# A change to a kernel

A Trainium2 kernel in raw Bass. Each change is traced through the code before it is run; then its result is given, and at the end why.

## The inputs

From the reference program:

~~~python
D_MODEL = 1024
BATCH = 1
SEQ = 512
DEPTH = 4
N_MIXERS = 4
EPS = 1e-6
CONV_WIDTH = 1024
CONV_K = 3
FOX_HEADS = 8
FOX_HEAD_DIM = 128
FOX_WIDTH = FOX_HEADS * FOX_HEAD_DIM
Q_BLOCK = 128
GDN_HEADS = 8
GDN_HEAD_DIM = 128
GDN_WIDTH = GDN_HEADS * GDN_HEAD_DIM
GDN_CONV_K = 4
GDN_CHUNK = 64
SWA_HEADS = 16
SWA_KV_HEADS = 4
SWA_GROUP = SWA_HEADS // SWA_KV_HEADS
SWA_HEAD_DIM = 64
SWA_WIDTH = SWA_HEADS * SWA_HEAD_DIM
SWA_KV_WIDTH = SWA_KV_HEADS * SWA_HEAD_DIM
WINDOW = 128
ROPE_THETA = 10000.0
N_CONV_LAYERS = (DEPTH + 3) // 4
N_FOX_LAYERS = (DEPTH + 2) // 4
N_GDN_LAYERS = (DEPTH + 1) // 4
N_SWA_LAYERS = DEPTH // 4
DEPTH_2 = 1
N_MEM = 256
SB_HEADS = 8
SB_HEAD_DIM = 64
SB_WIDTH = SB_HEADS * SB_HEAD_DIM
ML_HEADS = 4
ML_HEAD_DIM = 128
ML_WIDTH = ML_HEADS * ML_HEAD_DIM
ML_CONV = 4
ML_CHUNK = 128
XA_HEADS = 4
XA_HEAD_DIM = 128
XA_WIDTH = XA_HEADS * XA_HEAD_DIM
N_BRANCH = 3
D_FF = 2816
FF_CONV = 3
IN_TOTAL = sum(IN_SIZES)
_drawn_inputs = setup_inputs
def setup_inputs(seed=0):
    out = dict(first_inputs(seed))
    for name, value in second_inputs(seed + 1).items():
        if name != "x":
            out[name + "_2"] = value
    return out
def setup_inputs(seed=0):
    import zlib
    import numpy as np
    out = dict(_drawn_inputs(seed))
    spreads = {}
    factors = {'swa_sinks': 8.0,
     'g_mix_2': 4.313,
     'ml_conv_b_2': 64.0,
     'ml_b_i_2': 200.0,
     'ml_g_out_2': 34.358,
     'g_mem_2': 8.0,
     'xa_g_q_2': 8.0,
     'xa_g_k_2': 8.0,
     'g_ffn_2': 13.55,
     'ff_conv_b_2': 27.482}
    for name, (base, spread) in spreads.items():
        noise = np.random.default_rng([zlib.crc32(name.encode()), seed]).standard_normal(out[name].shape)
        drawn = base * np.exp(spread * noise) if base else spread * noise
        out[name] = __import__('jax').numpy.asarray(drawn.astype(out[name].dtype))
    for name, factor in factors.items():
        out[name] = (out[name] * factor).astype(out[name].dtype)
    return out
~~~

## The kernel

This version passes the check below. Parts that the changes do not touch are left out, as marked.

~~~python
from contextlib import ExitStack
import numpy as np
import concourse.bass as bass
from concourse import mybir
P = 128
T = 512
D = 1024
NT = T // P
ND = D // P
MEM = 256
FOX_H = GDN_H = 8
ML_H = XA_H = 4
SWA_H, SWA_KV = 16, 4
SB_H = 8
HD = 64
# ... lines 16 to 18 left out
NEG = -1e30
KU = 8
RAW, SPLIT, BANKS = 3, 3, 3
def stream():
    units, tiles = [], {}
    def tile(weight, i, kc, cols, operand, tokens=T, k0=0, tag=None):
        tiles[tag or (weight, i)] = len(tiles)
        for k in range(0, kc, KU):
            n = min(KU, kc - k)
            units.append((weight, i, k0 + k, n, cols, operand, tokens, k == 0, k + n == kc, len(tiles) - 1))
# ... lines 29 to 32 left out
        for part in (1, 2, 0, 3):
# ... lines 34 to 37 left out
        for part in range(4):
# ... lines 39 to 43 left out
        for part in range(4):
# ... lines 45 to 57 left out
        for part in range(4):
            tile("w_ml", part * ML_H + h, ND, P, "xw4")
    for j in range(SB_H // 2):
        for part in range(3):
# ... lines 62 to 81 left out
UNITS, TILES = stream()
LAST_UNIT = {u[9]: n for n, u in enumerate(UNITS)}
WEIGHTS = {u[0]: None for u in UNITS}
# ... lines 85 to 89 left out
for _n, _k in COL_NAMES:
    COL[_n] = sum(k for _, k in COL_NAMES[:len(COL)])
NCOL = sum(k for _, k in COL_NAMES)
ROW_NAMES = ["fox_b_f", "gdn_a_log", "gdn_dt_bias", "ml_b_i_2", "ml_b_f_2"]
SM = {"fox": 0, "swa": 32, "xa": 48}
SCORES = {"fox": 0, "swa": 32, "xa": 64}
SCALED = {"fox": 0, "swa": 32, "xa": 40}
# ... lines 97 to 103 stand in the diff
    m = {"ident": p == f, "ones": p >= 0 * f, "mean_d": (p >= 0 * f) / D, "mean_h": (p >= 0 * f) / P,
         "upper_incl": f >= p, "upper": f > p, "neg_lower_incl": -1.0 * (f <= p), "neg_ones": -1.0 * (p >= 0 * f),
         "causal_add": np.where(f <= p, 0, NEG), "window_add": np.where(f > p, 0, NEG)}
    half = HD // 2
    rot = np.zeros((P, P))
    for o in range(P):
        lo = o % HD < half
        rot[o + half if lo else o - half, o] = -1.0 if lo else 1.0
    m["rot"] = rot
# ... lines 113 to 126 stand in the diff
    freq = (np.float32(10000.0) ** (-np.arange(half, dtype=np.float32) / np.float32(half))).astype(np.float32)
    return np.ascontiguousarray(freq[np.arange(P) % half][:, None])
def block_program(nc, a, out):
    f32, f32r, i32 = mybir.dt.float32, mybir.dt.float32r, mybir.dt.int32
    ALU, ACT, AX = mybir.AluOpType, mybir.ActivationFunctionType, mybir.AxisListType
    mult, add, sub, mx, mn = ALU.mult, ALU.add, ALU.subtract, ALU.max, ALU.min
    with ExitStack() as ctx:
        def sb(name, shape, dt=f32):
            return ctx.enter_context(nc.sbuf_tensor(name, shape, dt))
        sems = {}
        def s(name):
            if name not in sems:
                sems[name] = ctx.enter_context(nc.semaphore(name))
            return sems[name]
        x = sb("x", [P, ND, T])
        xw_hi, xw_lo = sb("xw_hi", [P, ND, T], f32r), sb("xw_lo", [P, ND, T], f32r)
        y_hi, y_lo = sb("y_hi", [P, 8, T], f32r), sb("y_lo", [P, 8, T], f32r)
        with nc.sbuf_tensor("spare", [P, 8, T], f32) as spare:
# ... lines 145 to 147 left out
        w_hi, w_lo = sb("w_hi", [P, SPLIT, KU * P], f32r), sb("w_lo", [P, SPLIT, KU * P], f32r)
        rstd = sb("rstd", [P, T])
        cols, mats = sb("cols", [P, NCOL]), sb("mats", [P, len(MATS), P])
        rows = sb("rows", [8, len(ROW_NAMES)])
# ... lines 152 to 155 left out
        ps_lin = ctx.enter_context(nc.psum_tensor("ps_lin", [P, BANKS, T], f32))
        ps_att = ctx.enter_context(nc.psum_tensor("ps_att", [P, 4, T], f32))
        ps_aux = ctx.enter_context(nc.psum_tensor("ps_aux", [P, T], f32))
        operands = {"y": (y_hi, y_lo), "merged": (xw_hi, xw_lo), "u": (y_hi, y_lo)}
        def carve():
            at = [0]
# ... lines 162 to 174 left out
        def mat(name):
            return mats[:, MAT[name], :]
# ... lines 177 to 181 left out
        def blk(ap, i, n=1):
            return ap[:, i * P:(i + n) * P]
# ... lines 184 to 187 left out
        TWO_PI = [2 * np.pi, 6.28125, float(np.float32(0.0019350051879882812)), 2 * np.pi - 6.28125 - 0.0019350051879882812]
        PI_F = float(np.nextafter(np.float32(np.pi), np.float32(0)))
# ... lines 190 to 192 left out
        A = carve()
        conv = dict(c=A(T), u=A(2 + T), t=A(T), b=A(T), z=A(T), s=A(T))
        A = carve()
        fox = dict(q=A(2, T), k=A(2, T), v=A(2, T), z=A(2, T), L=A(NT, T), PT=A(NT, T), cb=A(T), vt=A(NT, P),
                   c=A(T), ab=A(T), r1=A(T), ones=A(T), st=A(3, NT))
        A = carve()
        gdn = dict(q=A(2, T), k=A(2, T), v=A(2, T), z=A(2, T), kb=A(T), qd=A(2, T), DT=A(T), LT=A(T), Tm=A(T), U=A(T),
                   QK=A(T), eG=A(2, T), kd=A(T), beta=A(T), g=A(T), u=A(3 + T), t=A(T), n=A(T),
                   S=A(P), cols=A(4, NT, 8), ea=A(1))
        gdn.update(be=gdn["kb"], el=gdn["qd"][:, 0, :], r1=gdn["DT"], r2=gdn["LT"], r3=gdn["kd"], ones=gdn["QK"],
                   nwT=gdn["LT"], vn=gdn["Tm"], X=[None] + [spare[:, i, :] for i in range(6)], kbg=spare[:, 6, :], vb=spare[:, 7, :])
        mem_sq = arena[:, 0:ND * MEM]
        A = carve()
        swa = dict(k=A(4, T), v=A(2, T), cos=A(T), sin=A(T), q=A(T), qr=A(T), z=A(3, T), L=[A(NT, 2 * P) for _ in range(3)],
                   PT=A(2, 2 * NT - 1, P), st=A(8, NT), s2=v_tmp[:])
        swa["L"].append(sq[:, 1:3, :].rearrange("p a (b c) -> p (a b) c", b=2))
        A = carve()
        mk = A(2 * ND, MEM)
        memx = spare[:, 4:8, :].rearrange("p a (c t) -> p (a c) t", t=MEM)
        kv_end = 2 * ND * MEM
        mem_k, mem_v = mk[:, 0:XA_H, :], mk[:, XA_H:2 * XA_H, :]
        A = carve()
# ... lines 215 to 217 left out
        ml.update(g=ml["t2"], ones=ml["rn"], r1=ml["den"])
        A = carve()
# ... lines 220 to 224 left out
        A = carve()
# ... lines 226 to 228 left out
        A = carve()
        ff = dict(v=A(2 + T), g=A(2 + T), tv=A(T), tg=A(2, T), s=A(2, T))
        A = carve()
        A(2 * XA_H * MEM)
        xf = A(ND, T)
        def tile_of(weight, i):
            return TILES[(weight, i)]
        def bank_read(t):
            return s(f"evacuated{t % BANKS}")
# ... lines 238 to 243 stand in the diff
        block = ctx.enter_context(nc.Block())
        @block.sync
        def _(sp):
            def weights(n):
                w, i, k0, kc, c = UNITS[n][:5]
                sp.dma_start(raw[:, n % RAW, 0:kc * c], a[w][i][:, k0 * c:(k0 + kc) * c]).then_inc(s(f"w_raw{n % RAW}"), 16)
            for m in range(ND):
# ... lines 251 to 253 left out
                if m in (0, 1, 3):
                    weights((m + 1) // 2)
            sp.dma_start(mats[:].rearrange("p a b -> p (a b)"), a["mats"]).then_inc(s("mats_in"), 16)
            sp.dma_start(rows[:], a["rows"]).then_inc(s("small_in"), 16)
            sp.dma_start(freq[:], a["freq"]).then_inc(s("small_in"), 16)
            sp.dma_start(sinks[:], a["sinks"]).then_inc(s("small_in"), 16)
            for n in range(RAW, len(UNITS)):
                sp.wait_ge(s("w_split"), n - RAW + 1)
                weights(n)
            for m in range(ND):
                sp.wait_ge(bank_read(TILES[("down", 2, m)]), reads(TILES[("down", 2, m)]))
# ... lines 265 to 267 left out
        def _(pool):
            pool.memset(v_tmp[:, 0:P], 1.0 / D).then_inc(s("mean_set"), 1)
            for n, (w, i, k0, kc, c, _, _, _, _, t) in enumerate(UNITS):
                pool.wait_ge(s(f"w_raw{n % RAW}"), 16 * (n // RAW + 1))
                if n >= SPLIT:
                    pool.wait_ge(s("unit_done"), n - SPLIT + 1)
                pool.tensor_scalar(w_hi[:, n % SPLIT, 0:kc * c], raw[:, n % RAW, 0:kc * c], 1.0, 0.0, mult, add).then_inc(s("w_rounded"), 1)
        @block.vector
        def _(dve):
# ... lines 277 to 280 left out
            def step(ins):
                ins.then_inc(s("dve_step"), 1)
                dve.wait_ge(s("dve_step"), made("dve_step"))
            def tt(o, p, q, op):
                return dve.tensor_tensor(o, p, q, op)
            def ts(o, p, a1, op0, a2=None, op1=None):
                return dve.tensor_scalar(o, p, a1, a2, op0, op1) if op1 else dve.tensor_scalar(o, p, a1, None, op0)
# ... lines 288 to 290 left out
            def subtract(n):
                kc, c = UNITS[n][3], UNITS[n][4]
                dve.wait_ge(s("w_rounded"), n + 1)
                tt(w_lo[:, n % SPLIT, 0:kc * c], raw[:, n % RAW, 0:kc * c], w_hi[:, n % SPLIT, 0:kc * c].bitcast(f32), sub).then_inc(s("w_split"), 1)
                lo_done[0] = n + 1
            def weights(t):
                while lo_done[0] < min(LAST_UNIT[t] + SPLIT, len(UNITS)):
                    subtract(lo_done[0])
            def take(t, ahead=True):
# ... lines 300 to 302 left out
                dve.wait_ge(s("unit_done"), LAST_UNIT[t] + 1)
                return ps_lin[:, t % BANKS, :], f"evacuated{t % BANKS}"
            def evac(t, dst, n=P, tokens=T, scale=None, ahead=True):
                ps, freed = take(t, ahead)
                tt(dst, ps[0:n, 0:tokens], (rstd if scale is None else scale)[0:n, 0:tokens], mult).then_inc(s(freed), 1)
                dve.wait_ge(s(freed), reads(t))
# ... lines 309 to 312 left out
            def normed(m, norm):
                name, base = NORM_COL[norm]
                ts(xw_hi[:, m, :], x[:, m, :], col(name, base + m), mult).then_inc(s("x_ready"), 1)
# ... lines 316 to 318 left out
            def add_square(k, m):
                if k and m:
                    dve.wait_ge(s("sq_ready"), ND * k + m + 1)
                    tt(sq[:, 0, :], sq[:, 0, :], sq[:, 1 + m % 2, :], add).then_inc(s("sq_added"), 1)
                    dve.wait_ge(s("sq_added"), made("sq_added"))
            def residual(tiles, norm, beside=None):
                for m in range(ND):
                    ps, freed = take(tiles[m])
                    tt(x[:, m, :], x[:, m, :], ps, add).then_inc(s(freed), 1)
                    dve.wait_ge(s(freed), reads(tiles[m]))
# ... lines 329 to 380 left out
            for r in range(FOX_H + 1):
# ... lines 382 to 384 left out
                if h >= 0:
                    st = F["st"]
                    dve.wait_ge(s("fox_cb"), h + 1)
                    for i in range(NT):
# ... lines 389 to 394 left out
                        ts(st[:, 0, i:i + 1], st[:, 0, i:i + 1], -1.0, mult).then_inc(s("sm_max"), 1)
# ... lines 396 to 398 left out
                if h >= 0:
                    for i in range(NT):
# ... lines 401 to 403 left out
                        ts(F["L"][:, i, 0:n], F["L"][:, i, 0:n], st[:, 2, i:i + 1], mult).then_inc(s("sm_p"), 1)
# ... lines 405 to 430 left out
            ts(F["r2"][R8, :], F["r2"][R8, :], row("gdn_dt_bias", 8), add).then_inc(s("softplus_in"), 1)
# ... lines 432 to 435 left out
            for c in range(NT):
                dve.tensor_tensor_scan(blk(F["g"][R8, :], c), blk(F["ones"][R8, :], c), blk(F["r2"][R8, :], c), 0.0, mult, add).then_inc(s("gdn_cumsum"), 1)
# ... lines 438 to 440 left out
            ts(F["r2"][R8, :], F["g"][R8, :], -1.0, mult).then_inc(s("rows_ready"), 1)
# ... lines 442 to 445 left out
            def gdn_tile(r, part):
# ... lines 447 to 461 left out
                for k in range(3):
                    yield
                    tap = stt(F["t"], F["u"][:, k:k + T], col("gdn_w_conv", k * 24 + j), F["t"], mult, add)
# ... lines 465 to 469 left out
                weights(t)
                yield
                if part:
                    dve.wait_ge(s("gdn_rn"), 2 * r + part)
                    dst = F["qkv"[part - 1]][:, r % 2, :]
# ... lines 475 to 482 stand in the diff
                dve.wait_ge(s("gdn_bcG"), h + 1)
                for c in range(NT):
                    stt(blk(F["DT"], c), blk(ps_att[:, 2, :], c), F["cols"][:, 3, c, h:h + 1], mat("before"), add, mn).then_inc(s("gdn_diff"), 1)
                dve.wait_ge(s("gdn_diff"), NT * (h + 1))
            def gdn_head(h, fill):
# ... lines 488 to 492 left out
                fill(GDN_FILL["tok"])
                dve.wait_ge(s("gdn_tok"), 2 * h + 1)
                step(tt(chunks(F["kbg"]), chunks(ps_att[:, 1, :]), column(1, h), mult))
                tt(chunks(F["kd"]), chunks(ps_att[:, 1, :]), column(2, h), mult).then_inc(s("gdn_kd"), 1)
                dve.wait_ge(s("gdn_tok"), 2 * h + 2)
                tt(chunks(F["vb"]), chunks(ps_att[:, 2, :]), column(0, h), mult).then_inc(s("gdn_vb"), 1)
                dve.wait_ge(s("gdn_vb"), h + 1)
                fill(GDN_FILL["squares"])
                fill(GDN_FILL["A"])
                if h:
                    gdn_out_scale(h - 1)
# ... lines 504 to 529 stand in the diff
                            if h:
                                gdn_out_gate(h - 1)
                        fill(1)
                fill(1)
                for c in range(NT):
                    dve.wait_ge(s("gdn_vn"), NT * h + c + 1)
                    dve.tensor_copy(blk(F["vn"], c), blk(ps_att[:, 1, :], c)).then_inc(s("gdn_vn_out"), 1)
                    dve.wait_ge(s("gdn_vn_out"), made("gdn_vn_out"))
                    if c < NT - 1:
                        dve.wait_ge(s("gdn_S"), (NT - 1) * h + c + 1)
                        if c == 0:
                            dve.tensor_copy(F["S"], ps_aux[:, 0:P]).then_inc(s("gdn_state"), 1)
                        else:
                            stt(F["S"], F["S"], F["eG"][:, h % 2, (c + 1) * P - 1:(c + 1) * P], ps_aux[:, 0:P], mult, add).then_inc(s("gdn_state"), 1)
# ... lines 544 to 555 left out
            for r in range(GDN_H + 1):
                done = 0
# ... lines 558 to 577 left out
            def mem_normed(m):
                if m == 0:
                    dve.wait_ge(s("mem_sq"), 4)
                    for n in (4, 2, 1):
                        tt(mem_sq[:, 0:n * MEM], mem_sq[:, 0:n * MEM], mem_sq[:, n * MEM:2 * n * MEM], add).then_inc(s("mem_added"), 1)
# ... lines 583 to 585 left out
            def swa_angles():
# ... lines 587 to 598 left out
                ts(rr, ang, PI_F, mn, -PI_F, mx).then_inc(s("swa_angle"), 1)
# ... lines 600 to 605 left out
            residual([tile_of("gdn_w_out", m) for m in range(ND)], 3, beside)
# ... lines 607 to 613 left out
            for kt in range(2):
                evac(tile_of("swa_w_in", 8 + kt), F["q"], )
                for g in range(2):
# ... lines 617 to 619 left out
                    tt(F["k"][:, 2 * kt + g, :], F["k"][:, 2 * kt + g, :], F["qr"], add).then_inc(s("swa_k"), 1)
# ... lines 621 to 628 left out
            def swa_query(j):
                ps, _ = take(tile_of("swa_w_in", j))
# ... lines 631 to 909 left out
        def _(act):
# ... lines 911 to 917 left out
            def activation(o, i, func, **k):
                if func in table and table[func] != loaded[0]:
                    loaded[0] = table[func]
                    act.preload_act_table_set(loaded[0])
                return act.activation(o, i, func, **k)
# ... lines 923 to 926 left out
            def step(ins):
                ins.then_inc(s("act_step"), 1)
                act.wait_ge(s("act_step"), made("act_step"))
# ... lines 930 to 947 left out
            def norm(tiles=None):
                k = norm_no[0]
                for m in range(ND):
                    if tiles:
                        act.wait_ge(bank_read(tiles[m]), reads(tiles[m]))
# ... lines 953 to 961 left out
            for j in range(ND):
                act.wait_ge(bank_read(tile_of("conv_w_in", 3 * ND + j)), reads(tile_of("conv_w_in", 3 * ND + j)))
                if j:
                    act.wait_ge(s("y_ready"), j)
# ... lines 966 to 974 left out
            for r in range(FOX_H + 1):
                h = r - 1
                st = F["st"]
                if h >= 0:
                    act.wait_ge(s("fox_bc"), h + 1)
                    activation(F["cb"], ps_aux[:], ACT.Copy).then_inc(s("fox_cb"), 1)
# ... lines 981 to 987 left out
                    activation(F["vt"].rearrange("p a b -> p (a b)"), ps_aux[:], ACT.Copy).then_inc(s("v_out"), 1)
                    act.wait_ge(s("v_out"), made("v_out"))
                    for j in range(1, NT, 2):
                        act.wait_ge(s("sm_turned"), NT * h + j + 1)
                        activation(F["PT"][:, j, j * P:], ps_att[:, j, j * P:], ACT.Copy).then_inc(s("fox_pt_act"), 1)
                        act.wait_ge(s("fox_pt_act"), made("fox_pt_act"))
                if r < FOX_H:
# ... lines 995 to 1002 stand in the diff
            act.wait_ge(bank_read(tile_of("gdn_w_beta", 0)), reads(tile_of("gdn_w_beta", 0)))
            activation(F["r1"][R8, :], F["r1"][R8, :], ACT.Tanh, scale=0.5).then_inc(s("gdn_tanh"), 1)
            act.wait_ge(s("gdn_tanh"), made("gdn_tanh"))
# ... lines 1006 to 1015 left out
            for c in range(NT):
                activation(blk(F["el"][R8, :], c), blk(F["g"][R8, :], c), ACT.Exp, scale=-1.0, bias=F["g"][R8, (c + 1) * P - 1:(c + 1) * P]).then_inc(s("gdn_eg"), 1)
# ... lines 1018 to 1039 left out
            def gdn_decay(h):
# ... lines 1041 to 1044 left out
                activation(F["DT"], F["DT"], ACT.Exp).then_inc(s("gdn_decay"), 1)
            def gdn_head(h, fill):
                gdn_decay(h)
                fill(GDN_FILL["tok"])
                if h:
                    gdn_rms(h - 1)
                fill(GDN_FILL["squares"])
                use(ACT.Silu)
                t = tile_of("gdn_w_in", 24 + h)
                act.wait_ge(bank_read(t), reads(t))
                activation(F["z"][:, h % 2, :], F["z"][:, h % 2, :], ACT.Silu).then_inc(s("z_silu"), 1)
# ... lines 1056 to 1069 stand in the diff
                activation(F["nwT"], ps_att[:, 2, :], ACT.Copy, scale=-1.0).then_inc(s("gdn_nw"), 1)
                fill(1)
                for c in range(NT - 1):
                    fill(1)
                act.wait_ge(s("gdn_out"), h + 1)
                if h:
                    act.wait_ge(s("y_ready"), 2 * ND + h)
                activation(v_tmp[:], ps_att[:, 0, :], ACT.Copy).then_inc(s("gdn_o"), 1)
# ... lines 1078 to 1085 left out
            for r in range(GDN_H + 1):
                done = 0
# ... lines 1088 to 1109 left out
            norm([tile_of("gdn_w_out", m) for m in range(ND)])
# ... lines 1111 to 1113 left out
            activation(F["cos"], F["cos"], ACT.Sin, scale=-1.0, bias=float(np.pi / 2)).then_inc(s("swa_sin"), 1)
            act.wait_ge(s("swa_sin"), made("swa_sin"))
            activation(F["sin"], F["sin"], ACT.Sin).then_inc(s("swa_sin"), 1)
            for vt in range(2):
                act.wait_ge(s("v_turned"), VT["swa"] + vt + 1)
                activation(F["v"][:, vt, :], ps_aux[:], ACT.Copy).then_inc(s("swa_v"), 1)
            def swa_raw(j):
                t = tile_of("swa_w_in", j)
                act.wait_ge(s("swa_qcos"), j + 1)
                activation(F["qr"], ps_lin[:, t % BANKS, :], ACT.Copy).then_inc(bank_read(t), 1)
            def swa_silu(j):
                use(ACT.Silu)
                act.wait_ge(bank_read(tile_of("swa_w_in", 12 + j)), reads(tile_of("swa_w_in", 12 + j)))
                activation(F["z"][:, j % 3, :], F["z"][:, j % 3, :], ACT.Silu).then_inc(s("z_silu"), 1)
            def swa_turned(j):
                if j:
                    act.wait_ge(s("sm_out"), 8 + j)
                for half in range(2):
                    for pairs in range(2):
                        act.wait_ge(s("sm_turned"), SCORES["swa"] + 2 * (2 * j + half) + pairs + 1)
                        b0, nb = (0, 3) if pairs == 0 else (3, 4)
                        activation(F["PT"][:, half, b0:b0 + nb, :].rearrange("p b c -> p (b c)"), ps_att[:, 2 * half + pairs, 0:nb * P], ACT.Copy).then_inc(s("swa_pt"), 1)
# ... lines 1136 to 1174 left out
            for r in range(ML_H + 1):
                h = r - 1
                for part in range(4):
# ... lines 1178 to 1204 left out
                    if r < ML_H:
# ... lines 1206 to 1210 left out
                        elif part == 3:
                            act.wait_ge(bank_read(t), reads(t))
# ... lines 1213 to 1215 left out
            def sb_logs(n):
                L, t = F["L"][n % 2], F["W"][n % 4]
                for b in range(NT):
                    act.wait_ge(s("sb_z"), NT * n + b + 1)
                    activation(L[:, OFF[b]:OFF[b] + T - b * P], ps_att[:, b, b * P:], ACT.Copy, scale=HD ** -0.5).then_inc(s("sb_L"), 1)
# ... lines 1221 to 1235 left out
            def xa_square(h):
                act.wait_ge(bank_read(tile_of("w_xa", h)), reads(tile_of("w_xa", h)))
# ... lines 1238 to 1243 left out
            def gate(n):
                act.wait_ge(bank_read(tile_of("w_gate", n)), reads(tile_of("w_gate", n)))
# ... lines 1246 to 1269 left out
        def _(pe):
            waited = {}
            def need(name, n):
                if n > waited.get(name, 0):
                    pe.wait_ge(s(name), n)
                    waited[name] = n
            at = [0, 0]
            y_layer = {"conv_w_out": 0, "fox_w_out": 1, "gdn_w_out": 2, "swa_w_out": 3}
            def project(chunks):
                for _ in range(chunks):
                    n, k = at
                    weight, i, k0, kc, c, operand, tokens, first, last, t = UNITS[n]
# ... lines 1282 to 1289 left out
                    elif operand == "mem":
                        need("mem_ready", kk + 1)
                        hi, lo = (z[:, (kk % 2) * MEM:(kk % 2 + 1) * MEM] for z in y_at(8 + kk // 2))
                    else:
                        base = {"w_ml_out_2": 4, "w_xa_out_2": 8}.get(operand, 0)
                        ready = {"w_sb_out_2": ("sb_y", kk + 1), "w_ml_out_2": ("ml_y", kk + 1), "w_xa_out_2": ("xa_y", kk + 1),
                                 "merged": ("merged", kk + 1), "u": ("u_ready", kk + 1)}.get(operand)
                        need(*(ready or ("y_ready", ND * y_layer[weight] + kk + 1)))
                        hi, lo = y_at((base + kk) % 12)
                    wh, wl = w_hi[:, slot, k * c:(k + 1) * c], w_lo[:, slot, k * c:(k + 1) * c]
                    o = ps_lin[0:c, bank, 0:tokens]
                    pe.matmul(o, wh, hi, start=first and k == 0, stop=False)
                    pe.matmul(o, wh, lo, start=False, stop=False)
                    ins = pe.matmul(o, wl, hi, start=False, stop=last and k == kc - 1)
# ... lines 1304 to 1327 stand in the diff
                    while at[0] < len(UNITS) and UNITS[at[0]][9] == t:
                        project(1)
            aux_reader = [("rstd_ready", 1)]
# ... lines 1331 to 1333 left out
            def mm(o, l, r, start=True, stop=True):
                return pe.matmul(o, l, r, start=start, stop=stop)
            def tr(o, i, n=P):
                return pe.transpose(o, i, mat("ident")[0:n, 0:n])
            def spread(o, rws, n, h):
                return mm(o, mat("ident")[0:n, h:h + 1].to_broadcast([n, P]), rws[0:n, :])
            def sum_squares(k):
                pe.wait_ge(*aux("rstd_ready", k + 1))
                pe.wait_ge(s("sq_added"), (ND - 1) * k)
                mm(ps_aux[:], mat("mean_d"), sq[:, 0, :]).then_inc(s("ss_done"), 1)
# ... lines 1344 to 1348 left out
            def first_tile(t, k):
                need("w_split", t + 1)
                need("xw_ready", k + 1)
                wh, wl = w_hi[:, t, k * P:(k + 1) * P], w_lo[:, t, k * P:(k + 1) * P]
# ... lines 1353 to 1355 left out
                if k == ND - 1:
                    last.then_inc(s("unit_done"), 1)
# ... lines 1358 to 1372 left out
            for r in range(FOX_H + 1):
# ... lines 1374 to 1377 left out
                if h >= 0:
# ... lines 1379 to 1381 left out
                    pe.wait_ge(bank_read(tile_of("fox_w_in", h)), reads(tile_of("fox_w_in", h)))
                    pe.wait_ge(bank_read(tile_of("fox_w_in", 8 + h)), reads(tile_of("fox_w_in", 8 + h)))
                    pe.wait_ge(s("fox_pt_dve"), 2 * h)
                    pe.wait_ge(s("fox_pt_act"), 2 * h)
                    for i in range(NT):
                        mm(ps_att[:, i, 0:(i + 1) * P], blk(F["q"][:, b, :], i), F["k"][:, b, 0:(i + 1) * P]).then_inc(s("sm_scores"), 1)
                if r < FOX_H:
                    tile()
                if h >= 0:
                    pe.wait_ge(bank_read(tile_of("fox_w_in", 16 + h)), reads(tile_of("fox_w_in", 16 + h)))
# ... lines 1392 to 1419 left out
            EARLY = 2 * ND - 1
# ... lines 1421 to 1428 left out
            def gdn_tile(r, part):
                if part in (1, 2):
                    pe.wait_ge(s("gdn_sq"), 2 * r + part)
                    pe.wait_ge(*aux("gdn_rn", 2 * r + part))
                    mm(ps_aux[:], mat("ones"), sq[:, 1, :]).then_inc(s("gdn_ss"), 1)
            def four(o, l, r, start=True, stop=True):
                for c in range(NT):
                    last = mm(blk(o, c), l(c), r(c), start, stop)
                return last
# ... lines 1438 to 1442 left out
            def gdn_head(h, fill):
                q_, k_, v_ = (F[n][:, h % 2, :] for n in "qkv")
                X, Y, Z, V = (ps_att[:, i, :] for i in range(4))
                B = lambda name: (lambda c: blk(F[name], c))
# ... lines 1447 to 1455 left out
                for c in range(NT):
                    last = tr(blk(Z, c), blk(v_, c))
# ... lines 1458 to 1460 left out
                fill(GDN_FILL["squares"])
                fill(GDN_FILL["A"])
                pe.wait_ge(s("gdn_kb"), h + 1)
                pe.wait_ge(s("gdn_osq"), h)
                four(X, lambda c: blk(k_, c), B("kb")).then_inc(s("gdn_A"), 1)
                pe.wait_ge(s("gdn_kd"), h + 1)
                four(Y, lambda c: blk(k_, c), lambda c: blk(q_, c)).then_inc(s("gdn_A"), 1)
                fill(GDN_FILL["U0"])
# ... lines 1469 to 1487 stand in the diff
                        pe.wait_ge(s("gdn_QK"), h + 1)
                    else:
# ... lines 1490 to 1506 stand in the diff
                        pe.wait_ge(s("gdn_nw"), h + 1)
                        pe.wait_ge(s("gdn_state"), (NT - 1) * h + c)
                        mm(blk(Y, c), blk(F["nwT"], c), F["S"], False, True).then_inc(s("gdn_vn"), 1)
                        mm(blk(X, c), F["S"], blk(F["qd"][:, h % 2, :], c), True, False)
                        if c == 1 and h < GDN_H - 1:
                            spread_decay(h + 1)
                        if c == 2 and h < GDN_H - 1:
                            spread_beta(h + 1)
                    pe.wait_ge(s("gdn_vn_out"), NT * h + c + 1)
                    if c < NT - 1:
                        pe.wait_ge(*aux("gdn_state", (NT - 1) * h + c + 1))
                        mm(ps_aux[:, 0:P], blk(F["kd"], c), blk(F["vn"], c)).then_inc(s("gdn_S"), 1)
                    last = mm(blk(X, c), blk(F["vn"], c), blk(F["QK"], c), not c, True)
# ... lines 1520 to 1526 stand in the diff
                pe.wait_ge(s("gdn_osq"), h + 1)
                mm(ps_aux[:], mat("mean_h"), sq[:, 0, :]).then_inc(s("gdn_oss"), 1)
            for r in range(GDN_H + 1):
                done = [0 if r else EARLY]
                def fill(n, r=r, done=done):
                    for _ in range(n):
                        if r < GDN_H and done[0] < 4 * ND:
# ... lines 1534 to 1539 stand in the diff
                fill(max(0, 4 * ND - done[0]))
                if not r:
# ... lines 1542 to 1548 stand in the diff
            tile(4)
            sum_squares(3)
            F = swa
            for kt in range(2):
                t = tile_of("swa_w_in", 8 + kt)
                pe.wait_ge(bank_read(t), reads(t))
                pe.wait_ge(s("gdn_o"), GDN_H)
                pe.wait_ge(s("gdn_nw"), GDN_H)
                pe.wait_ge(s("swa_k"), 2 * kt)
                for g in range(2):
                    mm(ps_att[:, 2 * g, :], mat(f"dup{g}"), F["q"])
                    mm(ps_att[:, 2 * g + 1, :], mat(f"duprot{g}"), F["q"]).then_inc(s("swa_kdup"), 1)
                tile()
            for vt in range(2):
                pe.wait_ge(bank_read(tile_of("swa_w_in", 10 + vt)), reads(tile_of("swa_w_in", 10 + vt)))
# ... lines 1564 to 1569 left out
            def swa_rotate(j):
                pe.wait_ge(bank_read(tile_of("swa_w_in", j)), reads(tile_of("swa_w_in", j)))
                pe.wait_ge(*aux("swa_q", j + 1))
                mm(ps_aux[:], mat("rot"), F["qr"]).then_inc(s("swa_qrot"), 1)
# ... lines 1574 to 1639 left out
            EARLY = 3
# ... lines 1641 to 1785 left out
def kernel(**inputs):
# ... lines 1787 to 1789 left out
    fox, gdn, win = i["fox_w_in"][0], i["gdn_w_in"][0], i["w_in_2"][0]
    at = np.cumsum([0, 512, 512, 512, 512, 512, 512, 512, 4, 4, 512, 3072])
# ... lines 1792 to 1815 left out
~~~

## The check

Each version is built for the chip and then run in the instruction-level simulator with its race detector on. The run must end, and the outputs must be finite and agree with the reference within bounds. A version can fail by a data race, a semaphore race, a deadlock, NaN or inf, wrong values, a read of memory that it has not written, or a refusal by the build. The simulator fills memory that was never written with NaN and refuses most reads of bytes that still belong to an earlier tile.

## Change 1, to the kernel above

~~~diff
--- before.py
+++ after.py
@@ -97,7 +97,7 @@
 VT = {"fox": 0, "swa": 8, "xa": 10, "ml": 12, "sb": 16}
 MATS = ["ident", "ones", "mean_d", "mean_h", "upper_incl", "upper", "neg_lower_incl", "neg_ones",
         "window_add", "causal_add", "rot"] + [f"dup{g}" for g in range(2)] + [f"duprot{g}" for g in range(2)] \
-    + ["before", "pairs0", "pairs12", "pairs34", "pairs56"]
+    + ["before", "pairs0_ident", "pairs1234", "pairs5"]
 MAT = {n: i for i, n in enumerate(MATS)}
 def constants():
     p, f = np.arange(P)[:, None], np.arange(P)[None, :]
@@ -113,14 +113,14 @@
     for g in range(2):
         dup = 1.0 * (p == g * HD + f % HD)
         m[f"dup{g}"], m[f"duprot{g}"] = dup, dup @ rot
-    m["before"] = np.where(p < f, 0, NEG)
-    m["pairs0"] = 1.0 * (p == f) - 1.0 * ((f % 2 == 1) & (p == f - 1))
+    m["before"] = np.where(p <= f, 0, NEG)
+    q, f = p % HD, np.arange(HD)[None, :]
+    m["pairs0_ident"] = np.concatenate([-1.0 * ((f % 2 == 1) & (q == f - 1)), 1.0 * (q == f)], axis=1)
     def pairs(l):
-        s, j = 1 << l, np.arange(P // 2)[None, :]
-        c = j // s * 2 * s + j % s
-        return 1.0 * (p == c) - 1.0 * ((p // (2 * s) == j // s) & (p % (2 * s) >= s))
-    for l in (1, 3, 5):
-        m[f"pairs{l}{l + 1}"] = np.concatenate([pairs(l), pairs(l + 1)], axis=1)
+        s, j = 1 << l, np.arange(HD // 2)[None, :]
+        return -1.0 * ((q // (2 * s) == j // s) & (q % (2 * s) >= s))
+    m["pairs1234"] = np.concatenate([pairs(l) for l in range(1, 5)], axis=1)
+    m["pairs5"] = np.concatenate([pairs(5), np.zeros((P, P - HD // 2))], axis=1)
     return np.ascontiguousarray(np.stack([m[n].astype(np.float32) for n in MATS], axis=1).reshape(P, -1))
 def inv_freq():
     half = HD // 2
@@ -238,6 +238,7 @@
         def reads(t):
             return t // BANKS + 1
         GDN_FILL = {"tok": 4, "squares": 4, "A": 5, "U0": 3}
+        LAST_FILL = sum(GDN_FILL.values())
         BRANCHES = ("w_sb_out_2", "w_ml_out_2", "w_xa_out_2")
         NORM_COL = [("norm_w", 0), ("norm_w", ND), ("norm_w", 2 * ND), ("norm_w", 3 * ND), ("g_mix_2", 0), ("g_ffn_2", 0)]
         X_IN = [("x_in0", 16), ("x_in1", 16), ("x_in2", 32), ("x_in2", 32), ("x_in3", 32), ("x_in3", 32), ("x_in4", 32), ("x_in4", 32)]
@@ -475,8 +476,8 @@
                     stt(dst, dst, GDN_SCALE if part == 1 else 1.0, F["n"], mult, mult).then_inc(s("gdn_qk"), 1)
             def chunks(ap):
                 return ap.rearrange("p (c t) -> p c t", c=NT)
-            def over_chunks(m):
-                return m.unsqueeze(1).to_broadcast([P, NT, m.shape[1]])
+            def over_chunks(m, n=P):
+                return m.unsqueeze(1).to_broadcast([n, NT, m.shape[1]])
             def column(i, h):
                 return F["cols"][:, i, :, h:h + 1].to_broadcast([P, NT, P])
             def gdn_decay(h):
@@ -504,26 +505,29 @@
                 dve.wait_ge(s("gdn_A"), 2 * h + 1)
                 dve.wait_ge(s("gdn_decay"), h + 1)
                 step(tt(F["LT"], ps_att[:, 0, :], F["DT"], mult))
-                step(tt(chunks(F["LT"]), chunks(F["LT"]), over_chunks(mat("ident")), add))
-                tt(chunks(F["U"]), chunks(F["LT"]), over_chunks(mat("pairs0")), mult).then_inc(s("gdn_U0"), 1)
-                step(tt(chunks(F["DT"]), chunks(F["DT"]), over_chunks(mat("ident")), add))
+                U0 = chunks(F["U"])[:, :, 0:HD]
+                for top in (0, HD):
+                    step(tt(U0[top:top + HD], chunks(F["LT"])[top:top + HD, :, top:top + HD], over_chunks(mat("pairs0_ident")[top:top + HD, 0:HD], HD), mult))
+                tt(U0, U0, over_chunks(mat("pairs0_ident")[:, HD:]), add).then_inc(s("gdn_U0"), 1)
                 dve.wait_ge(s("gdn_A"), 2 * h + 2)
                 tt(F["QK"], ps_att[:, 1, :], F["DT"], mult).then_inc(s("gdn_QK"), 1)
                 fill(GDN_FILL["U0"])
                 fill(1)
                 for l in range(1, 7):
                     d = 1 << l
-                    part = lambda ap, i: ap.rearrange("p (b two d) -> p b two d", two=2, d=d)[:, :, i, :]
-                    X = part(F["X"][l], 0).rearrange("p (c b) d -> p c b d", c=NT)
-                    sign = mat(f"pairs{(l - 1) // 2 * 2 + 1}{(l - 1) // 2 * 2 + 2}")[:, (l - 1) % 2 * HD:(l - 1) % 2 * HD + HD]
+                    part = lambda ap: ap[:, 0:NT * HD].rearrange("p (b two d) -> p b two d", two=2, d=d)[:, :, 0, :]
                     dve.wait_ge(s("gdn_XT"), 6 * h + l)
-                    tt(X, ps_att[:, 2, 0:2 * P].rearrange("p (c b d) -> p c b d", c=NT, d=d),
-                       over_chunks(sign).rearrange("p c (b d) -> p c b d", d=d), mult).then_inc(s("gdn_X"), 1)
+                    if l < 6:
+                        sign = mat("pairs1234")[:, (l - 1) * HD // 2:l * HD // 2] if l < 5 else mat("pairs5")[:, 0:HD // 2]
+                        tt(part(F["X"][l]).rearrange("p (c b) d -> p c b d", c=NT), ps_att[:, 2, 0:P].rearrange("p (c b d) -> p c b d", c=NT, d=d),
+                           over_chunks(sign).rearrange("p c (b d) -> p c b d", d=d), mult).then_inc(s("gdn_X"), 1)
+                    else:
+                        ts(F["X"][l][HD:, 0:NT * HD], ps_att[HD:, 2, 0:NT * HD], -1.0, mult).then_inc(s("gdn_X"), 1)
                     dve.wait_ge(s("gdn_X"), 6 * h + l)
                     fill(1)
                     if l < 6:
                         dve.wait_ge(s("gdn_TX"), 5 * h + l)
-                        dve.tensor_copy(part(F["Tm"], 0), ps_att[:, 1, 0:2 * P].rearrange("p (b d) -> p b d", d=d)).then_inc(s("gdn_T"), 1)
+                        tt(part(F["Tm"]), part(F["Tm"]), ps_att[:, 1, 0:P].rearrange("p (b d) -> p b d", d=d), add).then_inc(s("gdn_T"), 1)
                         dve.wait_ge(s("gdn_T"), 5 * h + l)
                         if l == 3:
                             step(tt(F["qd"][:, h % 2, :], q_, F["eG"][:, h % 2, :], mult))
@@ -995,8 +999,8 @@
                     act.wait_ge(bank_read(tile_of("fox_w_in", 24 + r)), reads(tile_of("fox_w_in", 24 + r)))
                     activation(F["z"][:, r % 2, :], F["z"][:, r % 2, :], ACT.Silu).then_inc(s("z_silu"), 1)
                     act.wait_ge(s("z_silu"), made("z_silu"))
-            for l in range(1, 7):
-                step(act.activation(gdn["X"][l].rearrange("p (c t) -> p c t", c=NT), mat("ident").unsqueeze(1).to_broadcast([P, NT, P]), ACT.Copy))
+            for l in range(1, 6):
+                step(act.activation(gdn["X"][l][:, 0:NT * HD].rearrange("p (c t) -> p c t", c=NT), mat("pairs0_ident")[:, HD:].unsqueeze(1).to_broadcast([P, NT, HD]), ACT.Copy))
             norm([tile_of("fox_w_out", m) for m in range(ND)])
             F = gdn
             R8 = slice(0, 8)
@@ -1056,14 +1060,18 @@
                 fill(GDN_FILL["A"])
                 fill(GDN_FILL["U0"])
                 act.wait_ge(s("gdn_U0T"), h + 1)
-                activation(F["Tm"], ps_att[:, 2, :], ACT.Copy).then_inc(s("gdn_T0"), 1)
+                activation(F["Tm"][:, 0:NT * HD], ps_att[:, 2, 0:NT * HD], ACT.Copy).then_inc(s("gdn_T0"), 1)
                 fill(1)
                 for l in range(1, 7):
                     d = 1 << l
                     fill(1)
                     act.wait_ge(s("gdn_XU"), 6 * h + l)
-                    activation(F["U"].rearrange("p (b two d) -> p b two d", two=2, d=d)[:, :, 1, :],
-                               ps_att[:, 3, 0:2 * P].rearrange("p (b d) -> p b d", d=d), ACT.Copy).then_inc(s("gdn_U"), 1)
+                    U = F["U"].rearrange("p (c t) -> p c t", c=NT)
+                    if l < 6:
+                        activation(U[:, :, 0:HD].rearrange("p c (b two d) -> p c b two d", two=2, d=d)[:, :, :, 1, :],
+                                   ps_att[:, 3, 0:P].rearrange("p (c b d) -> p c b d", c=NT, d=d), ACT.Copy).then_inc(s("gdn_U"), 1)
+                    else:
+                        activation(U[0:HD, :, HD:], ps_att[0:HD, 3, 0:NT * HD].rearrange("p (c t) -> p c t", c=NT), ACT.Copy).then_inc(s("gdn_U"), 1)
                     if l < 6:
                         fill(1)
                 act.wait_ge(s("gdn_w"), h + 1)
@@ -1304,24 +1312,26 @@
                     if k == kc - 1:
                         ins.then_inc(s("unit_done"), 1)
                     at[:] = (n, k + 1) if k < kc - 1 else (n + 1, 0)
+            def three_one(k, j):
+                n = at[0] + j
+                weight, i, _, kc, c, operand, tokens, first, last, t = UNITS[n]
+                if k == 0:
+                    need("w_split", n + 1)
+                    need(f"evacuated{t % BANKS}", reads(t - BANKS))
+                need("y_ready", ND * y_layer[weight] + k + 1)
+                wh, wl = w_hi[:, n % SPLIT, k * c:(k + 1) * c], w_lo[:, n % SPLIT, k * c:(k + 1) * c]
+                o = ps_lin[0:c, t % BANKS, 0:tokens]
+                pe.matmul(o, wh, y_hi[:, k, :], start=k == 0, stop=False)
+                pe.matmul(o, wh, y_lo[:, k, :], start=False, stop=False)
+                ins = pe.matmul(o, wl, y_hi[:, k, :], start=False, stop=k == kc - 1)
+                if k == kc - 1:
+                    ins.then_inc(s("unit_done"), 1)
             def three(k0, k1):
-                n0 = at[0]
                 for k in range(k0, k1):
-                    for n in range(n0, n0 + BANKS):
-                        weight, i, _, kc, c, operand, tokens, first, last, t = UNITS[n]
-                        if k == 0:
-                            need("w_split", n + 1)
-                            need(f"evacuated{t % BANKS}", reads(t - BANKS))
-                        need("y_ready", ND * y_layer[weight] + k + 1)
-                        wh, wl = w_hi[:, n % SPLIT, k * c:(k + 1) * c], w_lo[:, n % SPLIT, k * c:(k + 1) * c]
-                        o = ps_lin[0:c, t % BANKS, 0:tokens]
-                        pe.matmul(o, wh, y_hi[:, k, :], start=k == 0, stop=False)
-                        pe.matmul(o, wh, y_lo[:, k, :], start=False, stop=False)
-                        ins = pe.matmul(o, wl, y_hi[:, k, :], start=False, stop=k == kc - 1)
-                        if k == kc - 1:
-                            ins.then_inc(s("unit_done"), 1)
+                    for j in range(BANKS):
+                        three_one(k, j)
                 if k1 == ND:
-                    at[:] = (n0 + BANKS, 0)
+                    at[:] = (at[0] + BANKS, 0)
             def tile(n=1):
                 for _ in range(n):
                     t = UNITS[at[0]][9]
@@ -1469,19 +1479,27 @@
                 pe.wait_ge(s("gdn_vb"), h + 1)
                 pe.wait_ge(s("gdn_U0"), h + 1)
                 for c in range(NT):
-                    last = tr(blk(Z, c), blk(F["U"], c))
+                    for top in (0, HD):
+                        rows = slice(top, top + HD)
+                        last = mm(Z[rows, c * HD:(c + 1) * HD], F["U"][rows, c * P:c * P + HD], mat("ident")[rows, rows])
                 last.then_inc(s("gdn_U0T"), 1)
                 fill(1)
                 for l in range(1, 7):
                     d = 1 << l
-                    half = lambda ap, c, i: blk(ap, c).rearrange("p (b two d) -> p b two d", two=2, d=d)[:, :, i, :]
-                    to = lambda ap, c: ap[:, c * HD:(c + 1) * HD].rearrange("p (b d) -> p b d", d=d)
+                    n = HD // 2 if l < 5 else HD
+                    tiles = [(c, slice(b, b + n), b, b % HD) for c in range(NT) for b in range(0, P, n)]
+                    half = lambda ap, at, i: ap[:, at:at + HD].rearrange("p (b two d) -> p b two d", two=2, d=d)[:, :, i, :]
+                    to = lambda ap, c: ap[:, c * HD // 2:(c + 1) * HD // 2].rearrange("p (b d) -> p b d", d=d)
                     if l == 1:
                         pe.wait_ge(s("gdn_T0"), h + 1)
                     else:
                         pe.wait_ge(s("gdn_T"), 5 * h + l - 1)
-                    for c in range(NT):
-                        last = mm(to(Z, c), blk(F["LT"], c), half(F["Tm"], c, 0))
+                    if l < 6:
+                        for c, rows, b, off in tiles:
+                            last = mm(to(Z[rows], c), F["LT"][rows, c * P + b:c * P + b + n], half(F["Tm"][rows], c * HD, 0))
+                    else:
+                        for c in range(NT):
+                            last = mm(Z[HD:, c * HD:(c + 1) * HD], F["LT"][0:HD, c * P + HD:(c + 1) * P], F["Tm"][0:HD, c * HD:(c + 1) * HD])
                     last.then_inc(s("gdn_XT"), 1)
                     fill(1)
                     if l == 1:
@@ -1490,17 +1508,28 @@
                         pe.wait_ge(s("gdn_U"), 6 * h + l - 1)
                     pe.wait_ge(s("gdn_X"), 6 * h + l)
                     if l < 6:
+                        for c, rows, b, off in tiles:
+                            last = mm(to(Y[rows], c), F["U"][rows, c * P + off:c * P + off + n], half(F["X"][l][rows], c * HD, 0))
+                        last.then_inc(s("gdn_TX"), 1)
+                        for c, rows, b, off in tiles:
+                            last = mm(to(V[rows], c), F["X"][l][rows, c * HD + off:c * HD + off + n], half(F["U"][rows], c * P, 1))
+                    else:
                         for c in range(NT):
-                            last = mm(to(Y, c), blk(F["U"], c), half(F["X"][l], c, 0))
-                        last.then_inc(s("gdn_TX"), 1)
-                    for c in range(NT):
-                        last = mm(to(V, c), blk(F["X"][l], c), half(F["U"], c, 1))
+                            last = mm(V[0:HD, c * HD:(c + 1) * HD], F["X"][l][HD:, c * HD:(c + 1) * HD], F["U"][HD:, c * P:c * P + HD])
                     last.then_inc(s("gdn_XU"), 1)
                     if l < 6:
                         fill(1)
                 pe.wait_ge(s("gdn_U"), 6 * h + 6)
-                mm(blk(Y, 0), blk(F["U"], 0), blk(F["vb"], 0)).then_inc(s("gdn_vn"), 1)
-                four(Z, B("kbg"), B("U")).then_inc(s("gdn_w"), 1)
+                def solved(c, stop):
+                    mm(blk(Y, c)[0:HD, :], F["U"][0:HD, c * P:c * P + HD], blk(F["vb"], c)[0:HD, :], True, stop)
+                    mm(blk(Y, c)[HD:, :], F["U"][0:HD, c * P + HD:(c + 1) * P], blk(F["vb"], c)[0:HD, :], True, False)
+                    return mm(blk(Y, c)[HD:, :], F["U"][HD:, c * P:c * P + HD], blk(F["vb"], c)[HD:, :], False, stop)
+                solved(0, True).then_inc(s("gdn_vn"), 1)
+                for c in range(NT):
+                    mm(Z[:, c * P:c * P + HD], blk(F["kbg"], c)[0:HD, :], F["U"][0:HD, c * P:c * P + HD])
+                    mm(Z[:, c * P + HD:(c + 1) * P], blk(F["kbg"], c)[0:HD, :], F["U"][0:HD, c * P + HD:(c + 1) * P], True, False)
+                    last = mm(Z[:, c * P + HD:(c + 1) * P], blk(F["kbg"], c)[HD:, :], F["U"][HD:, c * P:c * P + HD], False, True)
+                last.then_inc(s("gdn_w"), 1)
                 fill(1)
                 for c in range(NT):
                     if c:
@@ -1520,7 +1549,7 @@
                     if c == NT - 1:
                         last.then_inc(s("gdn_out"), 1)
                     else:
-                        mm(blk(Y, c + 1), blk(F["U"], c + 1), blk(F["vb"], c + 1), True, False)
+                        solved(c + 1, False)
                         fill(1)
             def gdn_squares(h):
                 pe.wait_ge(*aux("gdn_rno", h + 1))
@@ -1534,6 +1563,8 @@
                             project(1)
                             if done[0] % ND == ND - 1:
                                 gdn_tile(r, done[0] // ND)
+                        if r == GDN_H and LAST_FILL <= done[0] < LAST_FILL + 12:
+                            three_one((done[0] - LAST_FILL) // BANKS, (done[0] - LAST_FILL) % BANKS)
                         done[0] += 1
                 if r:
                     gdn_head(r - 1, fill)
@@ -1542,7 +1573,8 @@
                     spread_decay(0)
                     spread_beta(0)
             gdn_squares(GDN_H - 1)
-            tile(ND - 2)
+            three(4, ND)
+            tile(ND - 2 - BANKS)
             pe.wait_ge(*aux("rstd_mem", 1))
             pe.wait_ge(s("mem_added"), 3)
             mm(ps_aux[:, 0:MEM], mat("mean_d"), mem_sq[:, 0:MEM]).then_inc(s("mem_ss"), 1)
~~~

### Trace

1. The diff in order.
- `MATS`: three masks replace four, so `mats` falls from 20 to 19 matrices.
- `constants`: `before` keeps its diagonal; masks are packed modulo 64.
- `LAST_FILL` = 4+4+5+3 = 16.
- `over_chunks` gains a partition count.
- DVE `gdn_head`: no identity adds to `LT` and `DT`; `U0` packed into 64 columns per chunk; `X`, `Tm` halved; level 6 separate.
- ACT: `X[1..5]` initialised with a packed identity; `Tm` and `U` copies resized.
- PE: `three` split into `three_one`; 64- and 32-row tiles in banks 1, 2, 3 of `ps_att`; `solved`; `three_one` in the last head's fill; `three(4, ND)`, then `tile(ND - 2 - BANKS)`.

2. Mask shapes. `f` becomes [1,64] and `q` is [128,1]. `pairs0_ident` is 64+64 columns. `pairs(l)` is 32 columns, four of them make 128. `pairs5` is 32+96. The stack accepts all of them. `before` is written before `f` is rebound.

3. Does losing the identity adds damage `QK`? The diagonal of `DT` is now exp(min(G−G, 0)), which is 1 up to rounding, as QK needs. `LT` has beta·k·k on its diagonal instead of 1. In `U0`, the strict mask drops that diagonal and `pairs0_ident[:, HD:]` adds 1. At levels 1–5 only rows of the second half against `Tm` rows of the first half survive the sign mask, and level 6 reads only `LT[0:HD, c*P+HD:]`, so the diagonal of `LT` never enters.

4. Level 1, d = 2, n = 32. Tiles are (c, rows b:b+32), b = 0, 32, 64, 96. The output `to(Z[rows], c)` is [32, 16, 2]; `half(Tm)` is [32, 16, 2]. DVE reads 0:128 as [128, 4, 16, 2], and `part(X)` is [128, 64, 2] split to the same. The sign slice is 0:32. Level 4 takes 96:128, with d = 16 and two blocks per chunk. Level 5 has n = 64, d = 32, one block, and `pairs5[:, 0:32]`. Shapes agree throughout.

5. Algebra. X holds −L21·T11 in its first-half columns and identity in its second-half columns, left by the ACT initialisation. U.T·X gives T22·(−L21·T11), which DVE adds to `Tm`; the first-half diagonal of X is no longer needed because the old value stays in `Tm`. X.T·U gives U12 above and U22 below. For b = 32, `off` = 32 selects the packed columns of that block. This holds.

6. Level 6. `Z[HD:]` = L21·T_A from `LT[0:HD, c*P+HD:]`. `X[6][HD:]` is its negative, written in full before `V[0:HD]` reads it, so dropping the initialisation of `X[6]` is harmless. ACT puts U12 at `U[0:HD, :, HD:]`. `solved` and the `kbg` products read U_A, U12 and U_B only; the unwritten lower right quarter of U is never read.

7. Flags. In `solved`, the second matmul has start=True on partitions 64–127 and clears only those quadrants; the third accumulates there. `solved(c + 1, False)` follows the finished chunk c. For Z, each start clears the bank's bits after the earlier columns are complete. The values are right.

8. Do row tiles collide? At levels 1–5 tile b writes its own quadrants. But `solved` writes `Y[HD:]` from rows 0:HD and then rows HD:, with no wait, and Z has the same pair. The Trainium skill's PSUM page says that TensorE writes from different row tiles into one bank and quadrant may collide, and that software must order them. Nothing orders these except the queue. Whether the simulator's detector models it cannot be seen, so this remains a possible B.

9. Other engines on these banks. PE's level-1 write to Z waits `gdn_T0`, and to Y waits `gdn_QK`. Each V write waits for the previous `gdn_U`. `solved(0)` follows `gdn_T` 5h+5 and `gdn_U` 6h+6. The `kbg` write follows `gdn_X` 6h+6. DVE's in-place `Tm` add comes after `gdn_TX`, which follows PE's wait on `gdn_T0`. DVE operand pairs start in one quadrant, and no instruction has two PSUM inputs. The name `rows` is local to PE's `gdn_head`; lines 1447 to 1455 are not shown.

10. Bookkeeping of `three_one`. The last head's fills total 16, then 1 after U0T, 6 after XT, 5 after XU, 1 after `gdn_w`, 3 in the chunk loop: 32. Counts 16 to 27 run k = 0..3, j = 0..2. Then `three(4, ND)` finishes and advances `at` by 3, and 3 tiles follow, 6 in all as before. `y_ready` 17..20 belongs to gdn heads 0..3, long finished.

11. Who supplies the weights for j = 0, 1, 2 during head 7? Let L be the unit of the last `gdn_w_in` tile; taking `gdn_w_out` to follow it directly, its first tiles are units L+1, L+2, L+3. PE does `need("w_split", n + 1)`, so j = 2 needs w_split ≥ L+4. DVE's rule is `while lo_done[0] < min(LAST_UNIT[t] + SPLIT, len(UNITS))`, and for the last `gdn_w_in` tile this stops at L+3: units L+1 and L+2 are split, L+3 is not. `w_split` is incremented only in DVE's `subtract`.

12. Next split. It comes at `weights(t)` for the first `gdn_w_out` tile. The printed call is in `residual([tile_of("gdn_w_out", m) ...], 3, beside)`, whose `take` comes after the whole head loop. Previously PE touched these units only after `gdn_squares(GDN_H - 1)`, when DVE was able to get there.

13. Run it. done = 16 (after U0T): `three_one(0, 0)` needs L+2, met. done = 17 (after XT, l = 1): `three_one(0, 1)` needs L+3, met. done = 18 (after XU, l = 1): `three_one(0, 2)` needs L+4 and blocks. DVE finishes level 1 and waits `gdn_XT` ≥ 6·7+2 = 44, which PE issues only after this fill. ACT waits `gdn_XU` 44. DVE never reaches `residual`. That is a cycle.

14. What might break the cycle: left-out DVE lines, such as 558 to 577 or the unprinted part of its `gdn_tile`, would have to call `weights` for `gdn_w_out` before DVE waits on level 2 of head 7. The diff adds no such call, and the old PE order did not require one. Those lines are left out.

15. Weighing. On the printed lines, the missing third split stops PE at level 1 of head 7 on every schedule. The row-tile accumulation would occur earlier, from head 0, but depends on the detector modelling it. The arithmetic is sound. The forecast is a deadlock, with real doubt from the omitted DVE lines.

Verdict before the run: it deadlocks (chance of passing: 42 in 100).

### Result

The version failed with a data race.

~~~text
PsumBankConflict: PSUM bank conflict (core 0): PE WRITE(ps_att) and the earlier PE WRITE(ps_att) both use PSUM bank 4, partitions 64-95, and nothing orders them: the earlier instruction is PE instruction #2638 and engine PE is only synchronized with PE instructions through #2636. PSUM collision: two Tensor Engine matmuls from different row tiles (stationary operands at SBUF partitions 0 and 64, tiling mode 64x64) write the same PSUM bank quadrant (partitions 64-127 and 64-127) without ordering. The PE array runs different row tiles of one tiling mode concurrently; on trn2 this is NRT error 1004 (PSUM_COLLISION) at 4 or more fp32 columns per matmul and silently wrong sums at 1-2 columns.
Prior Instruction I-11899 :  PE Matmult out=[dt.float32@ps_att_set+131584:[[2048, 64], [1, 128]]] in=[dt.float32@spare_set+3584:[[4096, 64], [1, 128]], dt.float32@arena_set+7232:[[12560, 64], [1, 64]]] start_tensor_calc=True stop_tensor_calc=False tile_size=(64, 64) tile_position=(0, 64) 
Current Instruction I-11900 :  PE Matmult out=[dt.float32@ps_att_set+131584:[[2048, 64], [1, 128]]] in=[dt.float32@spare_set+265728:[[4096, 64], [1, 128]], dt.float32@arena_set+811008:[[12560, 64], [1, 64]]] start_tensor_calc=False stop_tensor_calc=True tile_size=(64, 64) tile_position=(64, 64)  update:S[gdn_vn]++1
~~~

## Trying a fix

Step 8 found this: I-11899 and I-11900 are the last two matmuls of `solved`, from row tiles 0 and 64 into bank 4, partitions 64-127. The repair copies the lower block beside U12, making one 128-row operand, and mends the identical Z pairs too.

~~~diff
--- before.py
+++ after.py
@@ -1072,4 +1072,5 @@
                                    ps_att[:, 3, 0:P].rearrange("p (c b d) -> p c b d", c=NT, d=d), ACT.Copy).then_inc(s("gdn_U"), 1)
                     else:
+                        step(activation(U[HD:, :, HD:], U[HD:, :, 0:HD], ACT.Copy))
                         activation(U[0:HD, :, HD:], ps_att[0:HD, 3, 0:NT * HD].rearrange("p (c t) -> p c t", c=NT), ACT.Copy).then_inc(s("gdn_U"), 1)
                     if l < 6:
@@ -1523,11 +1524,9 @@
                 def solved(c, stop):
                     mm(blk(Y, c)[0:HD, :], F["U"][0:HD, c * P:c * P + HD], blk(F["vb"], c)[0:HD, :], True, stop)
-                    mm(blk(Y, c)[HD:, :], F["U"][0:HD, c * P + HD:(c + 1) * P], blk(F["vb"], c)[0:HD, :], True, False)
-                    return mm(blk(Y, c)[HD:, :], F["U"][HD:, c * P:c * P + HD], blk(F["vb"], c)[HD:, :], False, stop)
+                    return mm(blk(Y, c)[HD:, :], F["U"][:, c * P + HD:(c + 1) * P], blk(F["vb"], c), True, stop)
                 solved(0, True).then_inc(s("gdn_vn"), 1)
                 for c in range(NT):
                     mm(Z[:, c * P:c * P + HD], blk(F["kbg"], c)[0:HD, :], F["U"][0:HD, c * P:c * P + HD])
-                    mm(Z[:, c * P + HD:(c + 1) * P], blk(F["kbg"], c)[0:HD, :], F["U"][0:HD, c * P + HD:(c + 1) * P], True, False)
-                    last = mm(Z[:, c * P + HD:(c + 1) * P], blk(F["kbg"], c)[HD:, :], F["U"][HD:, c * P:c * P + HD], False, True)
+                    last = mm(Z[:, c * P + HD:(c + 1) * P], blk(F["kbg"], c), F["U"][:, c * P + HD:(c + 1) * P])
                 last.then_inc(s("gdn_w"), 1)
                 fill(1)
~~~

Both products keep their sums, and no second row tile at partition 64 is left after level 6. The `gdn_XU` wait already follows PE's wait for the level 5 `gdn_U`, so the copied block is final, and `step` completes the copy before PE is released. New risks are the mix of 64-row and 128-row matmuls in one bank, and the possible wait cycle of step 13, which the early failure hid. The latter weighs more. Chance of passing: 68 in 100.

The patched version deadlocked.

~~~text
DeadlockException: Deadlock detected!
simulate(): machine quiescent with 14 timeline(s) still parked — deadlock:
  Core 0: PE waits for DVE, DVE waits for PE.
  Core 0: PE is stuck at I-14681 (EventSemaphore, just before kernel.py:1325): w_split (Sem111) is 117 and must be >= 118. DVE I-4132 (TensorTensor, kernel.py:286) would add 1, but comes 43 instructions after I-4065, where DVE is stuck; 199 more instructions would add to it.
  Core 0: DVE is stuck at I-4065 (TensorTensor, kernel.py:286): gdn_XT (Sem161) is 43 and must be
~~~

### A second try, on top of the first

The first try's cause stands: the bank conflict is gone, and the cycle it hid now shows, that of steps 11 to 13. PE is stuck because `w_split` is 117 and must be 118. DVE is stuck on `gdn_XT`, which is 43, that is 6 · 7 + 1; the rest of its line is cut, but level 2 of head 7 needs 44. The change's `three_one` with j = 2 asks for the third output unit after level 1. The last input tile's `weights` stops at its unit plus `SPLIT`, one split short, and the next call likely comes only in `residual`, after head 7. The repair has to supply that split before DVE waits on level 2. Calling `weights` for the first `gdn_w_out` tile there raises the limit by one, to 118, while the interleaved projection stays.

~~~diff
--- before.py
+++ after.py
@@ -512,4 +512,6 @@
                 dve.wait_ge(s("gdn_A"), 2 * h + 2)
                 tt(F["QK"], ps_att[:, 1, :], F["DT"], mult).then_inc(s("gdn_QK"), 1)
+                if h == GDN_H - 1:
+                    weights(tile_of("gdn_w_out", 0))
                 fill(GDN_FILL["U0"])
                 fill(1)
~~~

Unit 117 needs `unit_done` 115, which counts the units through the last input tile; PE issues all of those before head 7. The raw load needs `w_split` 115, already reached. The new call therefore waits on nothing later, and `lo_done` keeps `residual` from splitting the unit twice. The `y_ready` counts 17 to 20 come from finished heads. A further fault in the output projection or a value mismatch remains possible, but weighs less. Chance of passing: 85 in 100.

The patched version passed the check.

The second run confirms that both faults are gone; the patched version was not run on a chip. Each half cures its fault. The `kbg` half was not tested alone. The price is one ACT copy and its wait per head, and the split by rows of the second half's products. A semaphore wait between the row tiles would also do. The `weights` call moves one split ahead of the waits for the levels of head 7, and it could stand earlier in that head. That the next call came only in `residual` was guessed from left-out lines.

## Why change 1 failed

The rule comes from the message and from the Trainium skill's PSUM page: TensorE writes from different row tiles may not be in one bank and quadrant at once, and software must order them. Before the change each product was a single matmul over all 128 rows, `mm(blk(Y, 0), blk(F["U"], 0), blk(F["vb"], 0))` and `four(Z, B("kbg"), B("U"))`, so there was no second row tile. A chip would be harmed: at 128 columns both sources give error 1004.

The second rule: a wait in one engine's stream must be met by work that the other engine reaches before it waits on a signal from behind that wait. Before the change, PE took the output units after `gdn_squares(GDN_H - 1)`, behind every signal of the last head.

The trace in hindsight. Step 8 found the exact pair and the rule, but closed it as "a possible B", assuming that the detector might not model it. Step 15 then ranked a fault of head 7 first. The skill page reports the collision as measured, the check names its race detector, and `solved` runs unconditionally from head 0. Queue order, the only order step 8 found, is not the synchronization that the page demands of software.

Step 7's "The values are right" holds only if the two writes are ordered.

The deadlock of steps 11 to 13 was real but came second: the first version stopped before it, and the first try's run met it. Step 14's doubt is settled by that run, since the left-out lines did not supply the split in time. The patched version, which adds the `weights` call, passed.

To carry over. When a full-array matmul is split along its contraction rows, check each pair of different row tiles that write one PSUM bank and quadrant with no wait between them, whether or not they accumulate or share columns. Queue order does not protect such a pair of one tiling mode, and where it runs on every head it ranks ahead of a fault met only in the last one. That later fault still has to be mended: when work moves earlier on one engine, check that what it waits for can also come earlier.
